# A change to a kernel

A Trainium2 kernel in raw Bass. Each change is traced through the code before it is run; then its result is given, and at the end why.

## The inputs

From the reference program:

~~~python
D_MODEL = 1024
BATCH = 1
SEQ = 2048
DEPTH = 1
D_MIX = D_MODEL
POOL_WINDOWS = (2, 4, 8, 16)
N_POOL_GROUPS = len(POOL_WINDOWS)
POOL_WIDTH = D_MIX // 4
POOL_GROUP = POOL_WIDTH // N_POOL_GROUPS
DIFF_WIDTH = D_MIX // 2
DIFF_HEAD_DIM = 64
DIFF_HEADS = DIFF_WIDTH // (2 * DIFF_HEAD_DIM)
SB_WIDTH = D_MIX - POOL_WIDTH - DIFF_WIDTH
SB_HEAD_DIM = 64
SB_HEADS = SB_WIDTH // SB_HEAD_DIM
D_IN = POOL_WIDTH + 3 * DIFF_WIDTH + 3 * SB_WIDTH
D_FF = -(-(8 * D_MODEL) // (3 * 256)) * 256
Q_BLOCK = 128
EPS = 1e-6
_first_inputs = first_inputs
_narrow_inputs = first_inputs
CHUNK = 128
MIX_WIDTH = D_MODEL
GMLP_WIDTH = MIX_WIDTH // 2
GMLP_GROUP_DIM = 128
N_GMLP_GROUPS = GMLP_WIDTH // GMLP_GROUP_DIM
RET_WIDTH = MIX_WIDTH - GMLP_WIDTH
RET_HEAD_DIM = 128
N_RET_HEADS = RET_WIDTH // RET_HEAD_DIM
ROPE_THETA = 10000.0
PROJ_SIZES = [GMLP_WIDTH, GMLP_WIDTH, GMLP_WIDTH, RET_WIDTH, RET_WIDTH, RET_WIDTH, RET_WIDTH]
PROJ_WIDTH = sum(PROJ_SIZES)
def setup_inputs(seed=0):
    out = dict(first_inputs(seed))
    for name, value in second_inputs(seed + 1).items():
        if name != "x":
            out[name + "_2"] = value
    return out
def setup_inputs(seed=0):
    import zlib
    import numpy as np
    out = dict(_drawn_inputs(seed))
    spreads = {}
    factors = {'lam_q1': 8.0, 'g_pre_2': 2.8, 'ret_gn_g_2': 2.67}
    for name, (base, spread) in spreads.items():
        noise = np.random.default_rng([zlib.crc32(name.encode()), seed]).standard_normal(out[name].shape)
        drawn = base * np.exp(spread * noise) if base else spread * noise
        out[name] = __import__('jax').numpy.asarray(drawn.astype(out[name].dtype))
    for name, factor in factors.items():
        out[name] = (out[name] * factor).astype(out[name].dtype)
    return out
~~~

## The kernel

This version passes the check below. Parts that the changes do not touch are left out, as marked.

~~~python
import math
from contextlib import ExitStack
import numpy as np
import concourse.bass as bass
from concourse import mybir
F32 = mybir.dt.float32
FR = mybir.dt.float32r
I32 = mybir.dt.int32
ACT = mybir.ActivationFunctionType
ALU = mybir.AluOpType
AX = mybir.AxisListType.X
S = 2048
HT = 1024
D = 1024
NKT = 8
EPS = 1e-6
BIGV = 3.0e38
NEGV = -1.0e30
C_IDENT, C_DMASK, C_SBMIN, C_SBMUL, C_CAUS = 0, 128, 256, 384, 512
C_RMASK, C_QDEC, C_KDEC, C_INVF, C_ICNT, C_IW = 640, 1152, 1664, 1668, 1732, 1764
C_END = 1766
def shape_constants():
# ... lines 23 to 33 left out
        sc = 128.0 ** -0.5
# ... lines 35 to 46 left out
def two_pi_parts():
    left, parts = 2 * math.pi, []
    for _ in range(3):
        e = math.floor(math.log2(left)) - 7
        p = math.floor(left / 2.0 ** e) * 2.0 ** e
        parts.append(p)
        left -= p
    return parts + [left]
class Slot:
    def __init__(self, ap):
        self.ap = ap
        self.free = []
class Ring:
    def __init__(self, slots):
        self.slots = slots
        self.n = 0
    def take(self):
        s = self.slots[self.n % len(self.slots)]
        self.n += 1
        return s
def build(nc, I, const, out, scr):
    queues = {k: [] for k in ("pe", "act", "dve", "pool", "sp")}
    count = {}
    with ExitStack() as ctx:
        def sem(name):
            s = ctx.enter_context(nc.semaphore(name))
            count[name] = 0
            return (name, s)
        esem = {k: sem("done_" + k) for k in ("pe", "act", "dve", "pool")}
        def op(e, f, *waits, inc=True):
            flat = []
            for w in waits:
                flat += w if isinstance(w, list) else [w]
            queues[e].append((flat, f, (esem[e][1], 1) if inc else None))
            if inc:
                count[esem[e][0]] += 1
                return (esem[e], count[esem[e][0]])
            return None
        def dma(e, s, o, i, *waits, slow=False):
            flat = []
            for w in waits:
                flat += w if isinstance(w, list) else [w]
            queues[e].append((flat, lambda g: g.dma_start(o, i, allow_slow_non_contiguous=slow), (s[1], 16)))
            count[s[0]] += 16
            return (s, count[s[0]])
        def sbt(name, n, dt=F32, stack=ctx):
            return stack.enter_context(nc.sbuf_tensor(name, [128, n], dt))
        BIG = sbt("BIG", 16384, FR)
        XH = sbt("XH", 8192)
        XS = sbt("XS", 8192)
        WF = sbt("WF", 8192, FR)
        RAW = sbt("RAW", 3072)
        EV = sbt("EV", 2048)
        CB = sbt("CB", 640)
        ST = sbt("ST", 512)
        GROW = sbt("GROW", 256)
        GPROW = sbt("GPROW", 1024)
        SM = sbt("SM", 512)
        with ExitStack() as lay:
            AT = sbt("AT", 4096, FR, lay)
        with ExitStack() as lay:
            R2 = sbt("R2", 4096, F32, lay)
        PS = [ctx.enter_context(nc.psum_tensor(f"PS{i}", [128, 512], F32)) for i in range(8)]
        bank = [Slot(p) for p in PS]
        def smc(a, n):
            return SM[:, a:a + n]
        G1C, G2C, GPC = smc(0, 8), smc(8, 8), smc(16, 8)
        SHC, SCC = smc(24, 8), smc(32, 8)
        PSC, DGC, SGC = smc(40, 2), smc(42, 1), smc(43, 1)
        BSC, CC = smc(44, 4), smc(48, 8)
        NLAM, LT = smc(56, 1), smc(57, 4)
        SS, RV, RT = smc(64, 16), smc(80, 16), smc(96, 16)
        RSTD = smc(112, 16)
        MX, NM, SUMS, SC2 = smc(128, 16), smc(144, 4), smc(160, 16), smc(176, 8)
        POSF, ONE = smc(192, 8), smc(200, 1)
        BN, MV = smc(208, 48), smc(256, 16)
        IWC = smc(272, 2)
        ICN = smc(280, 32)
        KDC = smc(312, 4)
        MODC = smc(320, 16)
        LAMV = smc(336, 128)
        LAMD = smc(464, 1)
        LAME = smc(468, 4)
# ... lines 130 to 151 left out
        def col(v, k):
            return v.rearrange("(k p) -> p k", p=128)
# ... lines 154 to 167 left out
        dma("sp", s_c, SGC[64:128, :], sg, slow=True)
        dma("sp", s_c, BSC, I["gmlp_bs_2"][0, :, :].rearrange("g t -> t g"), slow=True)
        for i, n in enumerate(("lam_q1", "lam_k1")):
            dma("sp", s_c, LAMV[:, 64 * i:64 * i + 64], I[n][0:1, :].broadcast_to([128, 64]))
        consts = (s_c, count["s_const"])
        t_one = op("dve", lambda e: e.memset(ONE, 1.0))
        t_l = op("dve", lambda e: e.tensor_tensor(LAMV[:, 0:64], LAMV[:, 0:64], LAMV[:, 64:128], ALU.mult), consts)
        t_l1 = op("dve", lambda e: e.reduce_sum(LAME[:, 0:1], LAMV[:, 0:64], AX), t_l)
        for i, n in enumerate(("lam_q2", "lam_k2")):
            t_lm = dma("sp", s_m, LAMV[:, 64 * i:64 * i + 64], I[n][0:1, :].broadcast_to([128, 64]), t_l1)
        t_l = op("dve", lambda e: e.tensor_tensor(LAMV[:, 0:64], LAMV[:, 0:64], LAMV[:, 64:128], ALU.mult), t_lm, t_l1)
# ... lines 179 to 182 left out
        t_nlam = op("dve", lambda e: e.tensor_scalar_add(NLAM, LAMD, -lam_init), t_d)
# ... lines 184 to 207 left out
        def cols_of(W, segs):
            Wv = W.rearrange("(k p) n -> p k n", p=128)
            def pieces(i, r):
                rv = r.rearrange("p (k n) -> p k n", k=4)
                at, res = 0, []
                for c0, n in segs:
                    res.append((rv[:, :, at:at + n], Wv[:, 4 * i:4 * i + 4, c0:c0 + n]))
                    at += n
                return res
            return pieces
        def rows_of(W, r0):
            def pieces(i, r):
                return [(r, W[r0 + 128 * i:r0 + 128 * i + 128, :])]
            return pieces
        class Stream:
            def __init__(self, reqs):
                self.reqs = list(reqs)
                self.ready = []
            def ahead(self):
                if self.reqs and len(self.ready) < 2:
                    self.ready.append(wprep(self.reqs.pop(0)))
            def next(self):
                if not self.ready:
                    self.ahead()
                return self.ready.pop(0)
# ... lines 233 to 235 left out
        xs = XS[:, :].rearrange("p (t d) -> p t d", t=8)
        ev = [Slot(EV[:, 512 * i:512 * i + 512]) for i in range(4)]
        ring_ev = Ring(ev)
        pring = Ring(bank)
        def split_psum(b, t_mm, hi, lo, scale=None, bias=None, waits=[], w=512):
            v = ring_ev.take()
            src = b.ap[:, 0:w]
# ... lines 243 to 245 left out
            elif bias is None:
                t = op("dve", lambda e: e.tensor_scalar(tmp, src, scale, None, ALU.mult), t_mm, v.free, waits)
            else:
                t = op("dve", lambda e: e.tensor_scalar(tmp, src, scale, bias, ALU.mult, ALU.add), t_mm, v.free, waits)
            b.free = [t]
            t_hi = op("act", lambda e: e.activation(hi, tmp, ACT.Copy), t, waits)
            t_lo = op("pool", lambda e: e.tensor_tensor(lo, tmp, hi.bitcast(F32), ALU.subtract), t_hi, waits)
            v.free = [t_hi, t_lo]
            return t_hi, t_lo
        def rstd_from(n, width, t_ss, src=SS, eps_scale=None):
            v, r, t, = RV[:, 0:n], RSTD[:, 0:n], RT[:, 0:n]
            a = op("dve", lambda e: e.tensor_scalar(v, src[:, 0:n] if src is SS else src, 1.0 / width, EPS, ALU.mult, ALU.add), t_ss)
            b = op("act", lambda e: e.activation(r, v, ACT.Ln), a)
            b = op("act", lambda e: e.activation(r, r, ACT.Exp, scale=-0.5), b)
            c = op("dve", lambda e: e.tensor_tensor(t, r, r, ALU.mult), b)
            c = op("dve", lambda e: e.tensor_tensor(t, t, v, ALU.mult), c)
            c = op("dve", lambda e: e.tensor_scalar(t, t, -0.5, 1.5, ALU.mult, ALU.add), c)
            return op("dve", lambda e: e.tensor_tensor(r, r, t, ALU.mult), c)
        st = {"big": [], "xs": [], "big_r": [], "rstd_r": []}
        def sumsq(src8, rdy):
            toks = []
            for t in range(8):
                toks.append(op("act", lambda e, t=t: e.activation(xs[:, t, :], src8[:, t, :], ACT.Square,
                                                                 accum_out=SS[:, t:t + 1]), rdy, st["xs"], st["rstd_r"]))
            return toks
# ... lines 271 to 286 left out
        def norm_in(rdy, scale_col, bias_col=None, waits=[]):
            t_ss = sumsq(xh, rdy)
            t_r = rstd_from(8, 1024, t_ss)
            toks = []
            for t in range(8):
                toks.append(op("dve", lambda e, t=t: e.tensor_scalar(xs[:, t, :], xh[:, t, :], RSTD[:, t:t + 1], None,
                                                                      ALU.mult), t_r, t_ss, rdy))
            st["rstd_r"] = [toks[-1]]
            st["big"], t_pe = transpose_in(xs, toks, scale_col, bias_col, waits)
            st["xs"] = [t_pe]
        def three(e_list, o, Ah, Al, Bh, Bl, start, stop, waits, last):
            op("pe", lambda e: e.matmul(o, Ah, Bh, start=start, stop=False), waits, inc=False)
            op("pe", lambda e: e.matmul(o, Ah, Bl, start=False, stop=False), inc=False)
            return op("pe", lambda e: e.matmul(o, Al, Bh, start=False, stop=stop), inc=last)
        def gemm_f(slot, f, j, b, waits):
            wh = slot.ap[0].rearrange("p (k n) -> p k n", k=8)
            wl = slot.ap[1].rearrange("p (k n) -> p k n", k=8)
            for k in range(8):
                fs = slice(128 * f, 128 * f + 128)
                ts = slice(512 * j, 512 * j + 512)
                t = three(None, b.ap[:, :], wh[:, k, fs], wl[:, k, fs], bigh[:, k, ts], bigl[:, k, ts],
                          k == 0, k == 7, (waits + b.free) if k == 0 else [], k == 7)
            return t
        def gemm_t(slot, t, b, waits, n=256):
            wh = slot.ap[0].rearrange("p (k n) -> p k n", k=8)
            wl = slot.ap[1].rearrange("p (k n) -> p k n", k=8)
            ts = slice(128 * t, 128 * t + 128)
            for k in range(8):
                r = three(None, b.ap[:, 0:n], bigh[:, k, ts], bigl[:, k, ts], wh[:, k, 0:n], wl[:, k, 0:n],
                          k == 0, k == 7, (waits + b.free) if k == 0 else [], k == 7)
            return r
        QS, KS, VS, US, YS = scr["QS"], scr["KS"], scr["VS"], scr["US"], scr["YS"]
# ... lines 319 to 328 left out
        def store_parts(n, s, t_hi, t_lo, dh, dl, view=lambda a: a):
            a = dma("sp", s_st[n], dh, view(s.ap[0]).bitcast(F32), t_hi)
            b = dma("sp", s_st[n], dl, view(s.ap[1]).bitcast(F32), t_lo)
            s.free = [b]
            return b
        at_free = {"t": []}
        def all_of(toks):
            best = {}
            for s, v in toks:
                if s[0] not in best or best[s[0]][1] < v:
                    best[s[0]] = (s, v)
            return list(best.values())
        for H in range(2):
# ... lines 342 to 353 left out
            for kind, c0, idx in blocks:
# ... lines 355 to 357 left out
                if kind in "uqk":
                    for f in range(2):
                        for j in range(2):
# ... lines 361 to 371 left out
                            else:
# ... lines 373 to 375 left out
                                t_hi, t_lo = split_psum(b, t_mm, s.ap[0], s.ap[1], 0.125 if kind == "q" else None,
                                                        waits=list(s.free))
                                Z = QS if kind == "q" else KS
                                stores.append(store_parts(n, s, t_hi, t_lo, Z[0, ft, :, sl], Z[1, ft, :, sl]))
                else:
                    for t2 in range(4):
# ... lines 382 to 392 left out
                        last = [t_mm]
                        t_hi, t_lo = split_psum(b, t_mm, s.ap[0], s.ap[1], waits=list(s.free))
                        r0 = tok0 + 256 * t2
                        for f in range(2):
# ... lines 397 to 421 left out
            sring = Ring(bank[0:4])
            tring = Ring(bank[4:6])
            oring = Ring(bank[6:8])
            L = tok0 + HT
            pa = [Slot(XS[:, 2048 * i:2048 * i + 2048]) for i in range(4)]
            for s in pa:
                s.free = list(st["xs"])
            ystores = []
            def load_head(j):
                kv, q = kvs[j % 2], qsl[j % 2]
                kk = kv.ap[:, 0:4096].rearrange("p (a t) -> p a t", a=2)
                vv = kv.ap[:, 4096:8192].rearrange("p (t a e) -> p t a e", a=2, e=128)
                qq = q.ap.rearrange("p (a t) -> p a t", a=2)
                for a in range(2):
                    t1 = dma("sp", s_q[j % 2], qq[:, a, :].bitcast(F32), QS[a, j, :, tok0:tok0 + HT], stores, q.free)
                    dma("sp", s_kv[j % 2], kk[:, a, 0:L].bitcast(F32), KS[a, j, :, 0:L], stores, kv.free)
                    t2 = dma("sp", s_kv[j % 2], vv[:, 0:L // 128, a, :].bitcast(F32),
                             VS[a, j, 0:L, :].rearrange("(t p) e -> p t e", p=128), stores, kv.free)
                kv.free, q.free = [], []
                return qq, kk, vv, [t1, t2], kv, q
            def qk(hd, r, qt, c, w):
                qq, kk, vv, t_ld, _, _ = hd
                b = sring.take()
                rs = slice(64 * r, 64 * r + 64)
                qs = slice(128 * qt, 128 * qt + 128)
                ks = slice(512 * c, 512 * c + w)
                t = three(None, b.ap[:, 0:w], qq[rs, 0, qs], qq[rs, 1, qs], kk[rs, 0, ks], kk[rs, 1, ks],
                          True, True, t_ld + b.free, True)
                return b, t
            def turn(src, w, t_src):
                b, s = tring.take(), tr.take()
                for i in range(w // 128):
                    t = op("pe", lambda e, i=i: e.transpose(b.ap[:, 128 * i:128 * i + 128],
                                                            src[:, 128 * i:128 * i + 128], ident),
                           t_src, b.free, inc=i == w // 128 - 1)
                hi, lo = s.ap[:, 0:w], s.ap[:, 512:512 + w]
                t_hi = op("act", lambda e: e.activation(hi, b.ap[:, 0:w], ACT.Copy), t, s.free)
                t_lo = op("dve", lambda e: e.tensor_tensor(lo, b.ap[:, 0:w], hi.bitcast(F32), ALU.subtract), t_hi, s.free)
                b.free = [t_lo]
                s.free = []
                return s, t_lo, t
            def pv(hd, s, t_s, c, w, o, e0, en, first, last):
                vv = hd[2]
                for i in range(w // 128):
                    kt = 4 * c + i
                    hi, lo = s.ap[:, 128 * i:128 * i + 128], s.ap[:, 512 + 128 * i:512 + 128 * i + 128]
                    fst, lst = first and i == 0, last and i == w // 128 - 1
                    op("pe", lambda e, hi=hi, kt=kt, fst=fst: e.matmul(o.ap[:, 0:2 * en], hi, vv[:, kt, :, e0:e0 + en],
                                                                      start=fst, stop=False, skip_group_check=True),
                       t_s, o.free if fst else [], inc=False)
                    t = op("pe", lambda e, lo=lo, kt=kt, lst=lst: e.matmul(o.ap[:, 0:en], lo, vv[:, kt, 0, e0:e0 + en],
                                                                          start=False, stop=lst, skip_group_check=True),
                           inc=i == w // 128 - 1)
                s.free = [t]
                return t
            def chunks(n):
                return [(c, min(512, 128 * n - 512 * c)) for c in range((n + 3) // 4)]
            heads = {0: load_head(0)}
            def finish_tile(j, O, t_o):
                o = O.ap.rearrange("p (t e) -> p t e", t=8)
                parts = 1 if j < 4 else 2
                en = 128 // parts
                tq = []
                for t in range(8):
                    for r in range(parts):
                        a = op("act", lambda e, t=t, r=r: e.activation(LAMV[:, 0:en], o[:, t, en * r:en * r + en], ACT.Square,
                                                                      accum_out=SS[:, parts * t + r:parts * t + r + 1]),
                               t_o, st["rstd_r"], tq[-1:])
                        tq.append(a)
                t_r = rstd_from(8 * parts, en, tq)
                ts = []
                for t in range(8):
                    for r in range(parts):
                        ts.append(op("dve", lambda e, t=t, r=r: e.tensor_scalar(
                            o[:, t, en * r:en * r + en], o[:, t, en * r:en * r + en],
                            RSTD[:, parts * t + r:parts * t + r + 1], None, ALU.mult), t_r, t_o))
                st["rstd_r"] = [ts[-1]]
                c0 = 256 + 128 * j
                d = dma("pool", s_o[j % 2], ys_v[:, 8 * H:8 * H + 8, c0:c0 + 128], o, ts[-1], yst["r"])
                O.free = [d]
                ystores.append(d)
            prev = None
            def diff_scores(it, r):
                hd, qt, n, p, m = it["hd"], it["qt"], it["n"], it["p"][r], it["m"]
                bs = []
                for c, w in chunks(n):
                    b, t = qk(hd, r, qt, c, w)
                    if c == (n - 1) // 4:
                        dg = b.ap[:, w - 128:w]
                        t = op("dve", lambda e, dg=dg: e.tensor_tensor(dg, dg, dmask, ALU.min), t)
                    t = op("dve", lambda e, b=b, w=w, c=c: e.reduce_max(MX[:, 8 * m + 4 * r + c:8 * m + 4 * r + c + 1], b.ap[:, 0:w], AX),
                           t, it["mfree"])
                    bs.append((c, w, b, t))
                k = len(bs)
                t_nm = op("dve", lambda e: e.tensor_reduce(NM[:, 2 * m + r:2 * m + r + 1], MX[:, 8 * m + 4 * r:8 * m + 4 * r + k],
                                                           AX, ALU.max, negate=True), t, it["mfree"])
                for c, w, b, t in bs:
                    tt = op("act", lambda e, b=b, w=w, c=c: e.activation(
                        p.ap[:, 512 * c:512 * c + w], b.ap[:, 0:w], ACT.Exp, bias=NM[:, 2 * m + r:2 * m + r + 1],
                        accum_out=SUMS[:, 8 * m + 4 * r + c:8 * m + 4 * r + c + 1]), t_nm, p.free, it["mfree"])
                    b.free = [tt]
                p.free = []
                it["t"][r] = tt
                it["nm"] = tt
                it["k"] = k
            def diff_out(it):
                m, k, n, hd = it["m"], it["k"], it["n"], it["hd"]
                p1, p2 = it["p"]
                sc = SC2[:, 4 * m:4 * m + 4]
                sums = SUMS[:, 8 * m:8 * m + 8].rearrange("p (r c) -> p r c", r=2)
                a = op("dve", lambda e: e.reduce_sum(sc[:, 0:2], sums[:, :, 0:k], AX), it["t"][0], it["t"][1])
                a = op("dve", lambda e: e.reciprocal(sc[:, 2:4], sc[:, 0:2]), a)
                a = op("dve", lambda e: e.tensor_scalar(sc[:, 1:2], sc[:, 3:4], sc[:, 0:1], NLAM, ALU.mult, ALU.mult), a, t_nlam)
                full = 128 * n
                a = op("dve", lambda e: e.scalar_tensor_tensor(p1.ap[:, 0:full], p2.ap[:, 0:full], sc[:, 1:2], p1.ap[:, 0:full],
                                                               ALU.mult, ALU.add), a)
                p2.free = [a]
                o = oring.take()
                pend = None
                cs = chunks(n)
                for i, (c, w) in enumerate(cs + [(None, None)]):
                    cur = None
                    if c is not None:
                        s, t_s, t_pe = turn(p1.ap[:, 512 * c:512 * c + w], w, [a])
                        cur = (s, t_s, c, w)
                        p1.free = [t_pe]
                    if pend is not None:
                        s0, ts0, c0, w0 = pend
                        t_pv = pv(hd, s0, [ts0], c0, w0, o, 0, 128, c0 == 0, c0 == len(cs) - 1)
                    pend = cur
                dst = it["O"].ap[:, 128 * it["qt"]:128 * it["qt"] + 128]
                x = op("dve", lambda e: e.tensor_scalar(dst, o.ap[:, 0:128], sc[:, 2:3], None, ALU.mult), t_pv, it["O"].free)
                x = op("dve", lambda e: e.scalar_tensor_tensor(dst, o.ap[:, 128:256], sc[:, 2:3], dst, ALU.mult, ALU.add), x)
                o.free = [x]
                it["done"] = x
                hd[4].free, hd[5].free = [t_pv], [t_pv]
            items = []
            for j in range(4):
                for qt in range(8):
                    items.append((j, qt))
            mfree = {0: [], 1: []}
            its = []
            for i, (j, qt) in enumerate(items + [(None, None)]):
                it = None
                if j is not None:
                    if qt == 0:
                        if j not in heads:
                            heads[j] = load_head(j)
                    if qt == 2 and j + 1 < 6:
                        heads[j + 1] = load_head(j + 1)
                    it = {"hd": heads[j], "qt": qt, "n": nk0 + qt + 1, "m": i % 2, "p": (pa[2 * (i % 2)], pa[2 * (i % 2) + 1]),
                          "t": {}, "O": ob[j % 2], "mfree": mfree[i % 2], "j": j}
                    diff_scores(it, 0)
                if prev is not None:
                    diff_out(prev)
                    mfree[prev["m"]] = [prev["done"]]
                    if prev["qt"] == 7:
                        finish_tile(prev["j"], prev["O"], prev["done"])
                if it is not None:
                    diff_scores(it, 1)
                prev = it
            aslot = Ring([Slot(XS[:, 512 * i:512 * i + 512]) for i in range(8)])
            cslot = Ring([Slot(XS[:, 4096 + 512 * i:4096 + 512 * i + 512]) for i in range(6)])
            for i, s in enumerate(aslot.slots):
                s.free = pa[i // 4].free
            for i, s in enumerate(cslot.slots):
                s.free = pa[2 + i // 4].free
            work = []
            for j in (4, 5):
                for qt in range(8):
                    for r in range(2):
                        cs = chunks(nk0 + qt + 1)[::-1]
                        g = {"j": j, "r": r, "qt": qt, "carry": None}
                        for i, (c, w) in enumerate(cs):
                            work.append({"g": g, "c": c, "w": w, "first": i == 0, "last": i == len(cs) - 1})
            def sb_a(x):
                g = x["g"]
                if g["j"] not in heads:
                    heads[g["j"]] = load_head(g["j"])
                if g["j"] == 4 and g["qt"] == 2 and 5 not in heads:
                    heads[5] = load_head(5)
                x["b"], t = qk(heads[g["j"]], g["r"], g["qt"], x["c"], x["w"])
                x["a"] = aslot.take()
                b, a, w = x["b"], x["a"].ap[:, 0:x["w"]], x["w"]
                t = op("act", lambda e: e.activation(a, b.ap[:, 0:w], ACT.Abs), t, x["a"].free)
                t = op("act", lambda e: e.activation(a, a, ACT.Exp, scale=-1.0), t)
                x["t"] = op("act", lambda e: e.activation(a, a, ACT.Ln, bias=1.0), t)
            def sb_b(x):
                g, b, a, w = x["g"], x["b"], x["a"].ap[:, 0:x["w"]], x["w"]
                x["cs"] = cslot.take()
                cc = x["cs"].ap[:, 0:w]
                t = op("dve", lambda e: e.scalar_tensor_tensor(a, b.ap[:, 0:w], 0.0, a, ALU.max, ALU.add), x["t"])
                if x["first"]:
                    t = op("dve", lambda e: e.tensor_tensor(a[:, w - 128:w], a[:, w - 128:w], sbmul, ALU.mult), t)
                init = 0.0 if g["carry"] is None else g["carry"][0]
                wt = [] if g["carry"] is None else [g["carry"][1]]
                t = op("dve", lambda e: e.tensor_tensor_scan(cc[:, ::-1], ONE.broadcast_to([128, w]), a[:, ::-1], init,
                                                             ALU.mult, ALU.add), t, wt, x["cs"].free, t_one)
                g["carry"] = (cc[:, 0:1], t)
                t = op("dve", lambda e: e.tensor_tensor(a, b.ap[:, 0:w], cc, ALU.subtract), t)
                b.free = [t]
                x["cs"].free = [t]
                if x["first"]:
                    t = op("dve", lambda e: e.tensor_tensor(a[:, w - 128:w], a[:, w - 128:w], sbmin, ALU.min), t)
                x["t"] = t
            def sb_c(x):
                a = x["a"].ap[:, 0:x["w"]]
                t = op("act", lambda e: e.activation(a, a, ACT.Exp), x["t"])
                x["s"], x["ts"], t_pe = turn(a, x["w"], [t])
                x["a"].free = [t_pe]
            def sb_d(x):
                g = x["g"]
                if x["first"]:
                    g["o"] = oring.take()
                o = g["o"]
                t = pv(heads[g["j"]], x["s"], [x["ts"]], x["c"], x["w"], o, 64 * g["r"], 64, x["first"], x["last"])
                heads[g["j"]][4].free = [t]
                heads[g["j"]][5].free = [t]
                if x["last"]:
                    O = ob[g["j"] % 2]
                    dst = O.ap[:, 128 * g["qt"] + 64 * g["r"]:128 * g["qt"] + 64 * g["r"] + 64]
                    y = op("dve", lambda e: e.tensor_copy(dst, o.ap[:, 0:64]), t, O.free)
                    y = op("dve", lambda e: e.tensor_tensor(dst, o.ap[:, 64:128], dst, ALU.add), y)
                    o.free = [y]
                    if g["qt"] == 7 and g["r"] == 1:
                        finish_tile(g["j"], O, y)
            nwork = len(work)
            for i in range(nwork + 3):
                if i < nwork:
                    sb_a(work[i])
                if 0 <= i - 1 < nwork:
                    sb_b(work[i - 1])
                if 0 <= i - 3 < nwork:
                    sb_d(work[i - 3])
                if 0 <= i - 2 < nwork:
                    sb_c(work[i - 2])
            att_pe = [(esem["pe"], count["done_pe"])]
            st["xs"] = att_pe + all_of([t for s in aslot.slots + cslot.slots for t in s.free])
            st["big_r"] = list(att_pe)
            for s in wslot:
                s.free = list(att_pe)
# ... lines 663 to 674 left out
            NU = 1040
# ... lines 676 to 735 left out
            def residual_gemm(ws, nblk, res):
                for i in range(nblk):
                    slot, t_w = ws.next()
                    ws.ahead()
                    for t in range(8):
                        b = pring.take()
                        t_mm = gemm_t(slot, t, b, t_w + st["big"])
                        res.append(sink(i, t, b, t_mm))
                    slot.free = [t_mm]
                return t_mm
            def sink(i, t, b, t_mm):
                dst = xh[:, t, 256 * i:256 * i + 256]
                x = op("dve", lambda e: e.tensor_tensor(dst, b.ap[:, 0:256], dst, ALU.add), t_mm)
                b.free = [x]
                return x
# ... lines 751 to 753 left out
            NG = 11
# ... lines 755 to 769 left out
            ACC = XS[:, 2048:5120]
# ... lines 771 to 832 left out
            if H == 0:
# ... lines 834 to 847 left out
                ONEM = XS[:, 7168:7296]
# ... lines 849 to 859 left out
            t_ss = sumsq(xh, [t_res])
            t_r = rstd_from(8, 1024, t_ss)
            gf = XS[:, 0:1024]
            t_gf = dma("sp", s_m, gf, I["final_norm_g"].rearrange("(a d) -> a d", a=1).broadcast_to([128, 1024]), t_ss)
            for t in range(8):
                x = op("dve", lambda e, t=t: e.scalar_tensor_tensor(xh[:, t, :], xh[:, t, :], RSTD[:, t:t + 1], gf, ALU.mult, ALU.mult),
# ... lines 866 to 889 left out
            YB = R2[:, 3072:4096]
# ... lines 891 to 925 left out
            nun = 0
            def store_y(c0, t_y):
                d = dma("pool", s_yu[0], ys_v[:, 8 * H:8 * H + 8, c0:c0 + 128], yb.ap.rearrange("p (t e) -> p t e", t=8), t_y, yst["r"])
                yb.free = [d]
                ystores.append(d)
            def layer_norm8(src, t_src, en=128):
                ts = []
                for c in range(8):
                    y = op("dve", lambda e, c=c: e.bn_stats(BN[:, 6 * c:6 * c + 6], src(c)), t_src, st["rstd_r"])
                    ts.append(y)
                for c in range(8):
                    y = op("dve", lambda e, c=c: e.bn_aggr(MV[:, 2 * c:2 * c + 2], BN[:, 6 * c:6 * c + 6]), ts[c], st["rstd_r"])
                mv = MV.rearrange("p (c a) -> p c a", a=2)
                return rstd_from(8, 1.0, [y], src=mv[:, :, 1])
            def load_row(src, n):
                g = grs[n % 2]
                t = dma("sp", s_gr[n % 2], g.ap, src.broadcast_to([128, 128]), g.free)
                return g, t
            def gmlp_steps(p, bufs, toks, n0):
                steps = []
                Gb = bufs[2].ap.rearrange("p (t n) -> p t n", t=8)
                for gi in range(2):
                    g = 2 * p + gi
                    B = bufs[gi].ap.rearrange("p (t n) -> p t n", t=8)
# ... lines 950 to 992 left out
            def ret_steps(h, bufs, toks, n0):
                A = bufs[0].ap.rearrange("p (t n) -> p t n", t=8)
                B = bufs[1].ap.rearrange("p (t n) -> p t n", t=8)
# ... lines 996 to 999 left out
                S_ = ST[:, 128 * h:128 * h + 128]
# ... lines 1001 to 1031 left out
                def s_b(c):
                    x = ctx_[c]
                    b = mring.take()
                    op("pe", lambda e: e.matmul(b.ap[:, 0:128], x["kT"].ap, x["qT"].ap, start=True, stop=True), x["ta"], b.free, inc=False)
                    t = op("pe", lambda e: e.matmul(b.ap[:, 128:256], x["kd"].ap, B[:, c, 0:128], start=True, stop=True), toks[1])
                    x["kT"].free = [t]
                    x["kd"].free = [t]
                    x["sm"] = small.take()
                    x["tb"] = op("dve", lambda e: e.tensor_tensor(x["sm"].ap, b.ap[:, 0:128], rmk[:, 128 * h:128 * h + 128], ALU.mult),
                                 t, x["sm"].free, t_r2)
                    x["bank"] = b
# ... lines 1043 to 1073 left out
                    def one(i=i):
                        if i < 8:
                            s_a(i)
                        if 0 <= i - 1 < 8:
                            s_b(i - 1)
                        if 0 <= i - 2 < 8:
                            s_c(i - 2)
# ... lines 1081 to 1132 left out
            def sink(i, t, b, t_mm):
                dst = xs[:, t, 256 * i:256 * i + 256]
                x = op("act", lambda e: e.activation(dst, b.ap[:, 0:256], ACT.Copy), t_mm, st["xs"])
                b.free = [x]
                return x
# ... lines 1138 to 1140 left out
            for t in range(8):
                t_ss.append(op("act", lambda e, t=t: e.activation(junk, xs[:, t, :], ACT.Square, accum_out=SS[:, t:t + 1]),
                               zs[-1:], st["rstd_r"], t_tmp, t_ss[-1:]))
            t_r = rstd_from(8, 1024, t_ss)
            outs = []
# ... lines 1146 to 1157 left out
        def play(e, name):
            seen = {}
            for waits, f, inc in queues[name]:
                for w in waits:
                    if w is None:
# ... lines 1163 to 1171 left out
        def _(e):
            play(e, "pe")
        @block.scalar
        def _(e):
            play(e, "act")
        @block.vector
        def _(e):
            play(e, "dve")
        @block.gpsimd
        def _(e):
            play(e, "pool")
        @block.sync
        def _(e):
            play(e, "sp")
            for s, v in ends:
                e.wait_ge(s[1], v)
_INS = ["x", "norm1_g", "w_in", "pool_w", "pool_scale", "lam_q1", "lam_k1", "lam_q2", "lam_k2", "diff_norm_g",
        "sb_norm_g", "w_out", "norm2_g", "w_gate", "w_up", "w_down", "final_norm_g", "c_2", "positions_2", "w_ada_2",
        "b_ada_2", "g_pre_2", "w_in_2", "gmlp_ln_g_2", "gmlp_ws_2", "gmlp_bs_2", "ret_gn_g_2", "w_out_2", "g_post_2"]
def kernel(**inputs):
# ... lines 1192 to 1195 left out
    for name in _INS:
        a = np.ascontiguousarray(inputs[name])
        arrays[f"in_{name}"] = a
        aps[name] = nc.dram_tensor(f"in_{name}", a.shape, mybir.dt.from_np(a.dtype), kind="ExternalInput").ap()
    arrays["shape_constants"] = shape_constants()
    const = nc.dram_tensor("shape_constants", [128, C_END], F32, kind="ExternalInput").ap()
    out = nc.dram_tensor("out_0", [1, S, D], F32, kind="ExternalOutput").ap()
    scr = {}
    for name, shape in (("QS", [2, 6, 128, S]), ("KS", [2, 6, 128, S]), ("VS", [2, 6, S, 128]),
                        ("US", [2, 128, S + 16]), ("YS", [S, D])):
        scr[name] = nc.dram_tensor("scratch_" + name, shape, F32, kind="Internal").ap()
# ... lines 1207 to 1210 left out
~~~

## The check

Each version is built for the chip and then run in the instruction-level simulator with its race detector on. The run must end, and the outputs must be finite and agree with the reference within bounds. A version can fail by a data race, a semaphore race, a deadlock, NaN or inf, wrong values, a read of memory that it has not written, or a refusal by the build. The simulator fills memory that was never written with NaN and refuses most reads of bytes that still belong to an earlier tile.

## Change 1, to the kernel above

~~~diff
--- before.py
+++ after.py
@@ -101,7 +101,7 @@
         ST = sbt("ST", 512)
         GROW = sbt("GROW", 256)
         GPROW = sbt("GPROW", 1024)
-        SM = sbt("SM", 512)
+        SM = sbt("SM", 592)
         with ExitStack() as lay:
             AT = sbt("AT", 4096, FR, lay)
         with ExitStack() as lay:
@@ -117,7 +117,7 @@
         NLAM, LT = smc(56, 1), smc(57, 4)
         SS, RV, RT = smc(64, 16), smc(80, 16), smc(96, 16)
         RSTD = smc(112, 16)
-        MX, NM, SUMS, SC2 = smc(128, 16), smc(144, 4), smc(160, 16), smc(176, 8)
+        MX, NM, SUMS, SC2 = smc(480, 32), smc(512, 32), smc(544, 32), smc(576, 16)
         POSF, ONE = smc(192, 8), smc(200, 1)
         BN, MV = smc(208, 48), smc(256, 16)
         IWC = smc(272, 2)
@@ -170,6 +170,7 @@
         for i, n in enumerate(("lam_q1", "lam_k1")):
             dma("sp", s_c, LAMV[:, 64 * i:64 * i + 64], I[n][0:1, :].broadcast_to([128, 64]))
         consts = (s_c, count["s_const"])
+        queues["act"].append(([], lambda e: e.preload_act_table_set("natural_log_exp_and_others"), None))
         t_one = op("dve", lambda e: e.memset(ONE, 1.0))
         t_l = op("dve", lambda e: e.tensor_tensor(LAMV[:, 0:64], LAMV[:, 0:64], LAMV[:, 64:128], ALU.mult), consts)
         t_l1 = op("dve", lambda e: e.reduce_sum(LAME[:, 0:1], LAMV[:, 0:64], AX), t_l)
@@ -252,7 +253,11 @@
             t_lo = op("pool", lambda e: e.tensor_tensor(lo, tmp, hi.bitcast(F32), ALU.subtract), t_hi, waits)
             v.free = [t_hi, t_lo]
             return t_hi, t_lo
-        def rstd_from(n, width, t_ss, src=SS, eps_scale=None):
+        def log_exp_tables():
+            queues["act"].append(([], lambda e: e.preload_act_table_set("natural_log_exp_and_others"), None))
+        def rstd_from(n, width, t_ss, src=SS, tables=False):
+            if tables:
+                log_exp_tables()
             v, r, t, = RV[:, 0:n], RSTD[:, 0:n], RT[:, 0:n]
             a = op("dve", lambda e: e.tensor_scalar(v, src[:, 0:n] if src is SS else src, 1.0 / width, EPS, ALU.mult, ALU.add), t_ss)
             b = op("act", lambda e: e.activation(r, v, ACT.Ln), a)
@@ -423,9 +428,6 @@
             tring = Ring(bank[4:6])
             oring = Ring(bank[6:8])
             L = tok0 + HT
-            pa = [Slot(XS[:, 2048 * i:2048 * i + 2048]) for i in range(4)]
-            for s in pa:
-                s.free = list(st["xs"])
             ystores = []
             def load_head(j):
                 kv, q = kvs[j % 2], qsl[j % 2]
@@ -500,92 +502,104 @@
                 d = dma("pool", s_o[j % 2], ys_v[:, 8 * H:8 * H + 8, c0:c0 + 128], o, ts[-1], yst["r"])
                 O.free = [d]
                 ystores.append(d)
-            prev = None
-            def diff_scores(it, r):
-                hd, qt, n, p, m = it["hd"], it["qt"], it["n"], it["p"][r], it["m"]
-                bs = []
-                for c, w in chunks(n):
-                    b, t = qk(hd, r, qt, c, w)
-                    if c == (n - 1) // 4:
+            pch = Ring([Slot(XS[:, 512 * i:512 * i + 512]) for i in range(16)])
+            for s in pch.slots:
+                s.free = list(st["xs"])
+            work = []
+            for j in range(4):
+                for qt in range(8):
+                    g = {"j": j, "qt": qt, "m": (8 * j + qt) % 4, "nc": len(chunks(nk0 + qt + 1)), "t": []}
+                    for c, w in chunks(nk0 + qt + 1):
+                        work.append({"g": g, "c": c, "w": w, "first": c == 0, "last": c == g["nc"] - 1})
+            mfree = {m: [] for m in range(4)}
+            def df_a(x):
+                g, c, w = x["g"], x["c"], x["w"]
+                j, m = g["j"], g["m"]
+                if x["first"] and j not in heads:
+                    heads[j] = load_head(j)
+                if x["first"] and g["qt"] == 2 and j + 1 not in heads:
+                    heads[j + 1] = load_head(j + 1)
+                x["p"] = []
+                for r in range(2):
+                    b, t = qk(heads[j], r, g["qt"], c, w)
+                    if x["last"]:
                         dg = b.ap[:, w - 128:w]
                         t = op("dve", lambda e, dg=dg: e.tensor_tensor(dg, dg, dmask, ALU.min), t)
-                    t = op("dve", lambda e, b=b, w=w, c=c: e.reduce_max(MX[:, 8 * m + 4 * r + c:8 * m + 4 * r + c + 1], b.ap[:, 0:w], AX),
-                           t, it["mfree"])
-                    bs.append((c, w, b, t))
-                k = len(bs)
-                t_nm = op("dve", lambda e: e.tensor_reduce(NM[:, 2 * m + r:2 * m + r + 1], MX[:, 8 * m + 4 * r:8 * m + 4 * r + k],
-                                                           AX, ALU.max, negate=True), t, it["mfree"])
-                for c, w, b, t in bs:
-                    tt = op("act", lambda e, b=b, w=w, c=c: e.activation(
-                        p.ap[:, 512 * c:512 * c + w], b.ap[:, 0:w], ACT.Exp, bias=NM[:, 2 * m + r:2 * m + r + 1],
-                        accum_out=SUMS[:, 8 * m + 4 * r + c:8 * m + 4 * r + c + 1]), t_nm, p.free, it["mfree"])
-                    b.free = [tt]
-                p.free = []
-                it["t"][r] = tt
-                it["nm"] = tt
-                it["k"] = k
-            def diff_out(it):
-                m, k, n, hd = it["m"], it["k"], it["n"], it["hd"]
-                p1, p2 = it["p"]
+                    nm = NM[:, 8 * m + 4 * r + c:8 * m + 4 * r + c + 1]
+                    sm = SUMS[:, 8 * m + 4 * r + c:8 * m + 4 * r + c + 1]
+                    t = op("dve", lambda e, b=b, nm=nm: e.tensor_reduce(nm, b.ap[:, 0:w], AX, ALU.max, negate=True), t, mfree[m])
+                    p = pch.take()
+                    t = op("act", lambda e, b=b, nm=nm, sm=sm, p=p: e.activation(p.ap[:, 0:w], b.ap[:, 0:w], ACT.Exp, bias=nm,
+                                                                              accum_out=sm), t, p.free, mfree[m])
+                    b.free = [t]
+                    p.free = []
+                    x["p"].append(p)
+                    g["t"].append(t)
+            def df_e(g):
+                m, k = g["m"], g["nc"]
+                nm = NM[:, 8 * m:8 * m + 8].rearrange("p (r c) -> p r c", r=2)[:, :, 0:k]
+                sm = SUMS[:, 8 * m:8 * m + 8].rearrange("p (r c) -> p r c", r=2)[:, :, 0:k]
+                f = MX[:, 8 * m:8 * m + 8].rearrange("p (r c) -> p r c", r=2)[:, :, 0:k]
                 sc = SC2[:, 4 * m:4 * m + 4]
-                sums = SUMS[:, 8 * m:8 * m + 8].rearrange("p (r c) -> p r c", r=2)
-                a = op("dve", lambda e: e.reduce_sum(sc[:, 0:2], sums[:, :, 0:k], AX), it["t"][0], it["t"][1])
-                a = op("dve", lambda e: e.reciprocal(sc[:, 2:4], sc[:, 0:2]), a)
-                a = op("dve", lambda e: e.tensor_scalar(sc[:, 1:2], sc[:, 3:4], sc[:, 0:1], NLAM, ALU.mult, ALU.mult), a, t_nlam)
-                full = 128 * n
-                a = op("dve", lambda e: e.scalar_tensor_tensor(p1.ap[:, 0:full], p2.ap[:, 0:full], sc[:, 1:2], p1.ap[:, 0:full],
-                                                               ALU.mult, ALU.add), a)
+                a = op("dve", lambda e: e.tensor_reduce(sc[:, 0:2], nm, AX, ALU.min), g["t"])
+                a0 = op("act", lambda e: e.activation(f[:, 0, :], nm[:, 0, :], ACT.Exp, scale=-1.0, bias=sc[:, 0:1]), a)
+                a1 = op("act", lambda e: e.activation(f[:, 1, :], nm[:, 1, :], ACT.Exp, scale=-1.0, bias=sc[:, 1:2]), a)
+                a = op("dve", lambda e: e.tensor_tensor(sm, sm, f, ALU.mult), a0, a1, g["t"])
+                a = op("dve", lambda e: e.reduce_sum(sc[:, 2:4], sm, AX), a)
+                a = op("dve", lambda e: e.reciprocal(sc[:, 2:4], sc[:, 2:4]), a)
+                b0 = op("dve", lambda e: e.tensor_scalar(f[:, 0, :], f[:, 0, :], sc[:, 2:3], None, ALU.mult), a)
+                b1 = op("dve", lambda e: e.tensor_scalar(f[:, 1, :], f[:, 1, :], sc[:, 3:4], NLAM, ALU.mult, ALU.mult), a, t_nlam)
+                g["e"] = [b0, b1]
+            def df_c(x):
+                g, c, w, (p1, p2) = x["g"], x["c"], x["w"], x["p"]
+                q1 = 8 * g["m"] + c
+                a = op("pool", lambda e: e.tensor_scalar(p1.ap[:, 0:w], p1.ap[:, 0:w], MX[:, q1:q1 + 1], None, ALU.mult), g["e"], g["t"])
+                a = op("dve", lambda e: e.scalar_tensor_tensor(p1.ap[:, 0:w], p2.ap[:, 0:w], MX[:, q1 + 4:q1 + 5], p1.ap[:, 0:w],
+                                                               ALU.mult, ALU.add), a, g["e"])
                 p2.free = [a]
-                o = oring.take()
-                pend = None
-                cs = chunks(n)
-                for i, (c, w) in enumerate(cs + [(None, None)]):
-                    cur = None
-                    if c is not None:
-                        s, t_s, t_pe = turn(p1.ap[:, 512 * c:512 * c + w], w, [a])
-                        cur = (s, t_s, c, w)
-                        p1.free = [t_pe]
-                    if pend is not None:
-                        s0, ts0, c0, w0 = pend
-                        t_pv = pv(hd, s0, [ts0], c0, w0, o, 0, 128, c0 == 0, c0 == len(cs) - 1)
-                    pend = cur
-                dst = it["O"].ap[:, 128 * it["qt"]:128 * it["qt"] + 128]
-                x = op("dve", lambda e: e.tensor_scalar(dst, o.ap[:, 0:128], sc[:, 2:3], None, ALU.mult), t_pv, it["O"].free)
-                x = op("dve", lambda e: e.scalar_tensor_tensor(dst, o.ap[:, 128:256], sc[:, 2:3], dst, ALU.mult, ALU.add), x)
-                o.free = [x]
-                it["done"] = x
-                hd[4].free, hd[5].free = [t_pv], [t_pv]
-            items = []
-            for j in range(4):
-                for qt in range(8):
-                    items.append((j, qt))
-            mfree = {0: [], 1: []}
-            its = []
-            for i, (j, qt) in enumerate(items + [(None, None)]):
-                it = None
-                if j is not None:
-                    if qt == 0:
-                        if j not in heads:
-                            heads[j] = load_head(j)
-                    if qt == 2 and j + 1 < 6:
-                        heads[j + 1] = load_head(j + 1)
-                    it = {"hd": heads[j], "qt": qt, "n": nk0 + qt + 1, "m": i % 2, "p": (pa[2 * (i % 2)], pa[2 * (i % 2) + 1]),
-                          "t": {}, "O": ob[j % 2], "mfree": mfree[i % 2], "j": j}
-                    diff_scores(it, 0)
-                if prev is not None:
-                    diff_out(prev)
-                    mfree[prev["m"]] = [prev["done"]]
-                    if prev["qt"] == 7:
-                        finish_tile(prev["j"], prev["O"], prev["done"])
-                if it is not None:
-                    diff_scores(it, 1)
-                prev = it
+                x["t"] = a
+                if x["last"]:
+                    mfree[g["m"]] = [a]
+            def df_t(x):
+                p1 = x["p"][0]
+                x["s"], x["ts"], t_pe = turn(p1.ap[:, 0:x["w"]], x["w"], [x["t"]])
+                p1.free = [t_pe]
+            def pv_stage(x, e0, en):
+                g = x["g"]
+                if x["first"]:
+                    g["o"] = oring.take()
+                o = g["o"]
+                hd = heads[g["j"]]
+                t = pv(hd, x["s"], [x["ts"]], x["c"], x["w"], o, e0, en, x["first"], x["last"])
+                hd[4].free, hd[5].free = [t], [t]
+                if x["last"]:
+                    O = ob[g["j"] % 2]
+                    dst = O.ap[:, 128 * g["qt"] + e0:128 * g["qt"] + e0 + en]
+                    y = op("dve", lambda e: e.tensor_copy(dst, o.ap[:, 0:en]), t, O.free)
+                    y = op("dve", lambda e: e.tensor_tensor(dst, o.ap[:, en:2 * en], dst, ALU.add), y)
+                    o.free = [y]
+                    return O, y
+                return None, None
+            def df_d(x):
+                O, y = pv_stage(x, 0, 128)
+                if O and x["g"]["qt"] == 7:
+                    finish_tile(x["g"]["j"], O, y)
+            nwork = len(work)
+            for i in range(nwork + 8):
+                if i < nwork:
+                    df_a(work[i])
+                if 0 <= i - 1 < nwork and work[i - 1]["last"]:
+                    df_e(work[i - 1]["g"])
+                if 0 <= i - 5 < nwork:
+                    df_c(work[i - 5])
+                if 0 <= i - 7 < nwork:
+                    df_d(work[i - 7])
+                if 0 <= i - 6 < nwork:
+                    df_t(work[i - 6])
             aslot = Ring([Slot(XS[:, 512 * i:512 * i + 512]) for i in range(8)])
             cslot = Ring([Slot(XS[:, 4096 + 512 * i:4096 + 512 * i + 512]) for i in range(6)])
-            for i, s in enumerate(aslot.slots):
-                s.free = pa[i // 4].free
-            for i, s in enumerate(cslot.slots):
-                s.free = pa[2 + i // 4].free
+            for s, p in zip(aslot.slots + cslot.slots, pch.slots):
+                s.free = list(p.free)
             work = []
             for j in (4, 5):
                 for qt in range(8):
@@ -626,35 +640,27 @@
                 x["t"] = t
             def sb_c(x):
                 a = x["a"].ap[:, 0:x["w"]]
-                t = op("act", lambda e: e.activation(a, a, ACT.Exp), x["t"])
-                x["s"], x["ts"], t_pe = turn(a, x["w"], [t])
+                x["t"] = op("act", lambda e: e.activation(a, a, ACT.Exp), x["t"])
+            def sb_t(x):
+                x["s"], x["ts"], t_pe = turn(x["a"].ap[:, 0:x["w"]], x["w"], [x["t"]])
                 x["a"].free = [t_pe]
             def sb_d(x):
                 g = x["g"]
-                if x["first"]:
-                    g["o"] = oring.take()
-                o = g["o"]
-                t = pv(heads[g["j"]], x["s"], [x["ts"]], x["c"], x["w"], o, 64 * g["r"], 64, x["first"], x["last"])
-                heads[g["j"]][4].free = [t]
-                heads[g["j"]][5].free = [t]
-                if x["last"]:
-                    O = ob[g["j"] % 2]
-                    dst = O.ap[:, 128 * g["qt"] + 64 * g["r"]:128 * g["qt"] + 64 * g["r"] + 64]
-                    y = op("dve", lambda e: e.tensor_copy(dst, o.ap[:, 0:64]), t, O.free)
-                    y = op("dve", lambda e: e.tensor_tensor(dst, o.ap[:, 64:128], dst, ALU.add), y)
-                    o.free = [y]
-                    if g["qt"] == 7 and g["r"] == 1:
-                        finish_tile(g["j"], O, y)
+                O, y = pv_stage(x, 64 * g["r"], 64)
+                if O and g["qt"] == 7 and g["r"] == 1:
+                    finish_tile(g["j"], O, y)
             nwork = len(work)
-            for i in range(nwork + 3):
+            for i in range(nwork + 4):
+                if 0 <= i - 2 < nwork:
+                    sb_c(work[i - 2])
                 if i < nwork:
                     sb_a(work[i])
                 if 0 <= i - 1 < nwork:
                     sb_b(work[i - 1])
+                if 0 <= i - 4 < nwork:
+                    sb_d(work[i - 4])
                 if 0 <= i - 3 < nwork:
-                    sb_d(work[i - 3])
-                if 0 <= i - 2 < nwork:
-                    sb_c(work[i - 2])
+                    sb_t(work[i - 3])
             att_pe = [(esem["pe"], count["done_pe"])]
             st["xs"] = att_pe + all_of([t for s in aslot.slots + cslot.slots for t in s.free])
             st["big_r"] = list(att_pe)
@@ -857,6 +863,7 @@
                     t_gp = op("dve", lambda e, ns=ns: e.tensor_tensor(GPROW[:, ns], GPROW[:, ns], rg[:, ns], ALU.mult), x, t_rg)
                 st["xs"] = [t_gp, t_m]
             st["xs"] = st["xs"] + all_of([t for s in sgs for t in s.free])
+            log_exp_tables()
             t_ss = sumsq(xh, [t_res])
             t_r = rstd_from(8, 1024, t_ss)
             gf = XS[:, 0:1024]
@@ -936,7 +943,7 @@
                 for c in range(8):
                     y = op("dve", lambda e, c=c: e.bn_aggr(MV[:, 2 * c:2 * c + 2], BN[:, 6 * c:6 * c + 6]), ts[c], st["rstd_r"])
                 mv = MV.rearrange("p (c a) -> p c a", a=2)
-                return rstd_from(8, 1.0, [y], src=mv[:, :, 1])
+                return rstd_from(8, 1.0, [y], src=mv[:, :, 1], tables=True)
             def load_row(src, n):
                 g = grs[n % 2]
                 t = dma("sp", s_gr[n % 2], g.ap, src.broadcast_to([128, 128]), g.free)
@@ -1141,7 +1148,7 @@
             for t in range(8):
                 t_ss.append(op("act", lambda e, t=t: e.activation(junk, xs[:, t, :], ACT.Square, accum_out=SS[:, t:t + 1]),
                                zs[-1:], st["rstd_r"], t_tmp, t_ss[-1:]))
-            t_r = rstd_from(8, 1024, t_ss)
+            t_r = rstd_from(8, 1024, t_ss, tables=True)
             outs = []
             for t in range(8):
                 x = op("dve", lambda e, t=t: e.scalar_tensor_tensor(xs[:, t, :], xs[:, t, :], RSTD[:, t:t + 1], GPROW[:, :],
~~~

### Trace

**Step 1. The hunks.**
- `SM` grows from 512 to 592 columns.
- `MX, NM, SUMS, SC2` move to columns 480, 512, 544, 576, with widths 32, 32, 32, 16.
- Activation table preloads, with no wait and no increment, join the ACT queue: at the start, in `rstd_from(tables=True)`, and before the final-norm `sumsq`.
- The four 2048-wide `pa` slots go. `pch` has sixteen 512-wide slots over `XS`.
- Differential attention becomes a per-chunk pipeline. `df_a` runs at lag 0, `df_e` at 1, `df_c` at 5, `df_d` at 7, `df_t` at 6. Statistics are kept per chunk, in four sets `m`.
- `aslot` and `cslot` inherit their frees from `pch`.
- `sb_c` is split into `sb_c` and `sb_t`, `sb_d` moves to lag 4, and `pv_stage` is shared.

**Step 2. Space and columns.** Bytes per partition: `BIG` 65536; `XH`, `XS`, `WF` 3 × 32768 = 98304; `RAW` 12288; `EV` 8192; `CB` 2560; `ST` 2048; `GROW` 1024; `GPROW` 4096; `SM` 2368; `AT` and `R2` share 16384 through the closed `lay` stacks. The sum is 212800. The Trainium skill's SBUF page gives about 208 KiB usable, so the sum fits with next to nothing to spare. In `SM`, `LAMV` ends at 464 and `LAME` at 472; the new blocks occupy 480 to 592 without overlap. Nothing printed collides.

**Step 3. Arithmetic of the chunked softmax.** `NM` holds minus the chunk maximum. `df_e` takes the minimum over chunks, which is minus the global maximum, and forms `f = exp(-nm + sc)`, at most 1. `sm * f` summed is the row sum. `f0` is scaled by `1/S1`, `f1` by `1/S2` and `NLAM`. `df_c` forms `p1*f0 + p2*f1`, which is the old result with the normalisation moved forward. The diagonal mask is applied on `x["last"]`, the old diagonal chunk. Pool's `tensor_scalar` touches SBUF only, so it is legal on memory grounds. The math holds.

**Step 4. Are the four statistics sets reused too early?** For H = 0, `nk0 + qt + 1` is 1 to 8 (taking `nk0` as 8·H, consistent with `L` and `tok0`). Chunk counts are 1,1,1,1,2,2,2,2, so a head has 12 items: qt 0 to 3 are items 0 to 3, qt 4 is 4,5, qt 5 is 6,7, qt 6 is 8,9, qt 7 is 10,11.
- Group 4 (m = 0) starts at item 4, while group 0's `df_c` is at iteration 5, so `mfree[0]` is still empty. Its first write is `NM`, on DVE, behind group 0's `sm, sm, f` op, which waited on `a0, a1`. The ACT write of `SUMS` waits on that new DVE token. Both are ordered after group 0's reads.
- `MX` of group 4 is written by `df_e` at iteration 6, after `df_c(0)` at 5, and ACT waits on a DVE token issued after it.
- Tightest: group 7 (items 10, 11) against group 11 (item 15), both m = 3. `df_e` of group 11 at iteration 16 precedes `df_c(11)` in the same iteration. It has `k` = 1 and writes columns 24 and 28 of `MX`; `df_c(11)` has c = 1 and reads 25 and 29. Disjoint. `df_c(10)` was issued at iteration 15.

The sets are safe, though only by column separation in the last case.

**Step 5. `pch` slots.** Item i takes slots 2i and 2i+1 mod 16. `p2.free` is set at i+5, `p1.free` at i+6, and reuse is at i+8. The reuse waits on `[a]` or `[t_pe]`. Closed. Slots 14 and 15 are not inherited by `aslot` or `cslot`. The later `att_pe` covers them, since the last transposes waited on the DVE merge that read `p2`.

**Step 6. PSUM banks.** `sring` has four banks; `df_a` takes two per item, and each `b.free` is the Exp token, itself behind the DVE reduce. `oring` hands one bank to each group and `o.free = [y]` guards the return. `df_d` precedes `df_t` in each iteration, so only one turned chunk is outstanding. Closed.

**Step 7. K/V buffers: is the head being replaced already finished?** `load_head(j)` uses `kvs[j % 2]`, so head 2 reuses head 0's buffer. The trigger is `if x["first"] and g["qt"] == 2 and j + 1 not in heads`, in `df_a`, at lag 0. The last reader of `vv` is `pv`, in `df_d`, at lag 7. `hd[4].free, hd[5].free = [t], [t]` is set only when `df_d` is emitted.

For H = 0 and j = 1, items start at 12 and qt = 2 is item 14. At iteration 14 `df_a(14)` is emitted first and calls `load_head(2)`. The latest `df_d` was at iteration 13, for item 6. So `kv.free` is `[pv of item 6]`, and the three kinds of DMA wait on `stores` plus that token. Items 7 to 11 of head 0 have their `pv` at iterations 14 to 18, later in the PE queue. They read `vv[:, kt, :, e0:e0 + en]` in the buffer that the `vv[:, 0:L // 128, a, :]` DMA overwrites.

**Step 8. Does any other wait order those accesses?** The DMA is on SP and its waits name only PE's count at item 6 and old stores. `pv(7)` waits on `t_s` and, when it is the group's first, on `o.free`; neither includes the head-2 load. Head 2's load token is first waited on by `qk` of item 24, far behind. `kv.free = []` is later overwritten by `pv(7)`'s token, but the DMAs already carry their wait lists. Nothing orders the V write against those five reads in either direction. The removed loop was free of this: there `diff_out` lagged by one tile, so head j-1 had ended by qt = 2.

The K half is not at fault: head 0's last `qk` is item 11, issued before `pv(6)` on PE, and the Trainium skill's TensorE page says matmuls complete in program order.

**Step 9. Other heads.** H = 0 repeats this at j = 2 (`load_head(3)` against head 1) and j = 3 (`load_head(4)` against head 2). In H = 1 the counts are 3,3,3,3,4,4,4,4, 28 items per head. At j = 1, qt = 2 is item 34 and `df_d` has reached item 26, so item 27 is still exposed. The stick-breaking load of head 5 occurs after the differential pipeline is drained, so it is ordered.

**Step 10. The rest.** `sb_c` at lag 2 reads the token `sb_b` set at lag 1; `sb_t` at 3 and `sb_d` at 4 keep order, and eight `aslot` entries exceed the lag. `pv_stage` with `e0 = 64r`, `en = 64` reproduces the old copy and add. The preloads only select a set, and `natural_log_exp_and_others` holds exp and ln. The bodies of `play`, `wprep`, `split_psum` and `transpose_in` are partly left out, so their handling is not judged.

**Step 11. Weighing.** The fault is the early K/V reload: the SP DMA into `vv` of head 0 is unordered with the PE reads of items 7 to 11. The missing edge exists on every schedule, so the race detector should meet it in the first half, at head 1's third query tile. Wrong attention values could follow from it but come second. The forecast is a data race.

Verdict before the run: it fails with a data race (chance of passing: 4 in 100).

### Result

The version failed with a data race.

~~~text
RaceCondition: Single-core race (core 0)
READ(BIG) without proper synchronization with prior op WRITE(BIG) that updates s_kv0 to 96, but this READ only waited on s_kv0 >= 64. The prior op is SDMA packets on HWDGE queue of SP (qSPDynamicHW) engines 0,1,2,3,4,5,6,7,8,9,10,11,12,13,14,15 (#157 on engine 0).
Prior Instruction I-42922 :  SP DMACopy out=[dt.float32@BIG_set+4096:[[16384, 128], [256, 8], [1, 128]]] in=[dt.float32@scratch_VS_set+524288:[[128, 128], [16384, 8], [1, 128]]] queue=qSPDynamicHW mode=Copy oob_is_err=True cce_op=AluOpType.bypass single_packet=False ant_dge_precooked=True  update:S[s_kv0]+=16
Current Instruction I-1631 :  PE Matmult wait:S[done_dve]>=207 out=[dt.float32@PS7_set:[[512, 128], [1, 256]]] in=[dt.float32r@BIG_set+5120:[[16384, 128], [1, 256]], dt.float32r@WF_set+7168:[[8192, 128], [1, 128]]] start_tensor_calc=False stop_tensor_calc=False tile_size=(128, 128) tile_position=(0, 0) 
~~~

## Trying a fix

Step 7 found it: the write is head 2's V load (`VS` offset 524288 = 2·2048·128), lifting `s_kv0` to 96; the read, `kt` = 4 of head 0, saw 64. The load must follow head 0's last `pv`, iteration 18; `qt` 6 starts at 20.

~~~diff
--- before.py
+++ after.py
@@ -518,5 +518,5 @@
                 if x["first"] and j not in heads:
                     heads[j] = load_head(j)
-                if x["first"] and g["qt"] == 2 and j + 1 not in heads:
+                if x["first"] and g["qt"] == 6 and j + 1 not in heads:
                     heads[j + 1] = load_head(j + 1)
                 x["p"] = []
~~~

For H = 0, `qt` 6 opens at offset 8 of a head; the previous head's last `df_d` is at offset 6, so `kv.free` and `q.free` hold its final token. For H = 1 the offsets are 20 and 6. The same line serves heads 1 to 4. No cyclic wait appears, since that token comes from PE work queued earlier. A fault in left-out code, or a later one hidden by this race, remains the main risk. Chance of passing: 88 in 100.

The patched version passed the check.

The run confirms that the reload at `qt` 6 is ordered; the patched version was not run on a chip. The patch cures the fault and gives up some early loading: in the first half a head is requested 4 items before its first use, not 10, head 1 included, though it replaces no differential head. A load in `df_d` after the last `pv` would not rest on the offset of `qt` 6. The item counts take `nk0`, on a left-out line, as 8·H.

## Why change 1 failed

The deciding rule comes from the code: when the code emits a reload, the slot's `free` must hold its last reader's token or one that comes after that read, unless the issuing engine has already waited for such a token, because the DMA keeps the wait list that it was given. Before the change `diff_out` lagged by one tile, so that token was set before `qt` 2. A chip could be harmed too (not run): DMA and PE are ordered only by semaphores, so the new V can replace the old.

The trace in hindsight. The forecast was right. Steps 7 and 8 decided it, and both hold. Recounted, the 12 and 28 items per head, item 34 against item 27 in the second half, and the 212800 bytes all hold. The result settles the V reload only; the statistics sets of step 4 and the `pch` slots of step 5 rest on the code, and the patched version passed with both. Step 4 took `nk0` as 8·H, and step 9 relies on it; the value stands on a left-out line and fits `L = tok0 + HT`.

To carry over. When a loop is turned into a pipeline with deeper lags, recheck each buffer reload that is triggered at the front stage: when that reload is emitted, its waits, or earlier ones of its issuing engine, must already order it after the last read of the buffer, whichever stage makes that read.
